# A change to a kernel

A Trainium2 kernel in raw Bass. Each change is traced through the code before it is run; then its result is given, and at the end why.

## The inputs

From the reference program:

~~~python
D_MODEL = 2048
BATCH = 1
SEQ = 256
DEPTH = 1
PLE_DIM = 256
EPS = 1e-6
N_HEADS_MLA = 16
Q_LORA = 512
KV_LORA = 512
QK_NOPE = 128
QK_ROPE = 64
V_DIM = 128
QK_DIM = QK_NOPE + QK_ROPE
ROPE_THETA = 10000.0
Q_BLOCK = 128
SSM_EXPAND = 2
D_INNER = SSM_EXPAND * D_MODEL
SSM_HEADDIM = 64
N_HEADS_SSM = D_INNER // SSM_HEADDIM
SSM_GROUPS = 8
HEADS_PER_GROUP = N_HEADS_SSM // SSM_GROUPS
D_STATE = 128
CONV_WIDTH = 4
CHUNK = 256
CONV_DIM = D_INNER + 2 * SSM_GROUPS * D_STATE
D_FF = ((8 * D_MODEL // 3 + 255) // 256) * 256
IN_SPLITS = (Q_LORA, KV_LORA, QK_ROPE, D_INNER, CONV_DIM, N_HEADS_SSM, D_MODEL, D_MODEL)
D_IN_PROJ = Q_LORA + KV_LORA + QK_ROPE + D_INNER + CONV_DIM + N_HEADS_SSM + 2 * D_MODEL
kernel_name = "hybrid_mla_ssd_gated_block"
~~~

The reference program's inputs, by name, type and shape:

~~~text
x: float32 [1, 256, 2048]
p: float32 [1, 1, 256, 256]
positions: int32 [1, 256]
mix_norm_pre: float32 [1, 2048]
mix_norm_post: float32 [1, 2048]
w_in: float32 [1, 2048, 15488]
q_norm: float32 [1, 512]
w_uq: float32 [1, 512, 3072]
kv_norm: float32 [1, 512]
w_ukv: float32 [1, 512, 4096]
conv_w: float32 [1, 4, 6144]
conv_b: float32 [1, 6144]
dt_bias: float32 [1, 64]
a_log: float32 [1, 64]
d_skip: float32 [1, 64]
ssm_norm: float32 [1, 4096]
w_attn_o: float32 [1, 2048, 2048]
w_ssm_o: float32 [1, 4096, 2048]
w_out: float32 [1, 2048, 2048]
ffn_norm_pre: float32 [1, 2048]
ffn_norm_post: float32 [1, 2048]
w_gate: float32 [1, 2048, 5632]
w_up: float32 [1, 2048, 5632]
w_down: float32 [1, 5632, 2048]
ple_norm_pre: float32 [1, 2048]
ple_norm_post: float32 [1, 2048]
w_ple_gate: float32 [1, 2048, 2048]
w_ple: float32 [1, 256, 2048]
~~~

## The kernel

This version passes the check below. Parts that the changes do not touch are left out, as marked.

~~~python
from contextlib import ExitStack
import numpy as np
import concourse.bass as bass
from concourse import mybir
F32 = mybir.dt.float32
F32R = mybir.dt.float32r
I32 = mybir.dt.int32
ALU = mybir.AluOpType
ACT = mybir.ActivationFunctionType
D_MODEL, SEQ, PLE_DIM, EPS = 2048, 256, 256, 1e-6
HEADS, Q_LORA, KV_LORA, NOPE, ROPE, VDIM = 16, 512, 512, 128, 64, 128
QK = NOPE + ROPE
# ... lines 13 to 28 left out
P = 128
KT = D_MODEL // P
NEG = -1.0e30
RING = 4
CHUNK = 1024
# ... lines 34 to 51 left out
V_MIXPRE, V_MIXPOST, V_FFPRE, V_FFPOST, V_PLPRE, V_PLPOST, V_QN, V_KVN = 0, 16, 32, 48, 64, 80, 96, 100
# ... lines 53 to 58 left out
def build(nc, x, p_in, positions, mix_norm_pre, mix_norm_post, w_in, q_norm, w_uq, kv_norm, w_ukv,
# ... lines 60 to 62 left out
    V, S, T = nc.vector, nc.scalar, nc.tensor
# ... lines 64 to 68 left out
    U0 = LO0 + RING * CHUNK * 4
# ... lines 70 to 75 left out
        at = [start]
# ... lines 77 to 85 left out
    ident, tri, ones, tri_ones = cst[:, 0:128], cst[:, 128:256], cst[:, 256:384], cst[:, 128:384]
# ... lines 87 to 95 left out
    kr, r_q, r_kv = keep[:, 0, :], keep[:, 1, :], keep[:, 2, :]
# ... lines 97 to 99 left out
    ssq = const("ssq", [P, 3, 2, 4])
    hss = const("hss", [P, 2, 2, 4])
    st = const("st", [P, 5, 4, 2])
    def at(name, shape, offset, dt=F32):
        return nc.alloc_sbuf_tensor_at(name, list(shape), dt, offset=offset)
# ... lines 105 to 139 left out
    sg = gated("sg", [P, 2, 512])
    prod = gated("prod", [P, 2, 512])
# ... lines 142 to 150 left out
    qp = attn("qp", [P, SEQ])
# ... lines 152 to 155 left out
    sc = attn("sc", [P, 2, 384])
    pt = attn("pt", [P, 2, 384])
    mx, nm, ls, rl = (attn(n, [P, 2, 2]) for n in ("mx", "nm", "ls", "rl"))
    junk = [at("junk_w", [P, 2, 512], G0), at("junk_d", [P, 2, 512], U0 + 4 * 2048),
            at("junk_g", [P, 2, 512], G0 + 10 * 2048)]
    dgr = at("dgr", [P, 2, P], G0 + 4 * 2048)
    wp = at("wp", [P, D_MODEL], U0)
    fg = at("fg", [P, 2, SEQ], T0)
    fu = at("fu", [P, 2, SEQ], T0 + 2048)
    gx = at("gx", [P, 2, SEQ], T0 + 4096)
    ux = at("ux", [P, 2, SEQ], T0 + 6144)
    p_tok = at("p_tok", [P, 2, PLE_DIM], U0 + 12 * 2048)
    pc = at("pc", [P, 2, 2, SEQ], U0 + 14 * 2048, F32R)
    ee = at("ee", [P, 2, D_MODEL], G0)
    ga = at("ga", [P, 2, 512], G0 + 8 * 2048)
    wpc = at("wpc", [P, D_MODEL], G0 + 12 * 2048)
    psum = nc.alloc_psum_tensor("acc", [P, 8, 512], F32)
# ... lines 173 to 178 stand in the diff
    CREDIT = {"sg_so": 1, "so_ev": 1, "sg_ao": 1, "ao_ev": 1, "ffg_ev": 1, "ffu_ev": 1, "ssm_lo": 1}
    ACCQ = (0, 1, 3, 4, 6)
    names = {}
    def sem(name):
        if name not in names:
            names[name] = nc.alloc_semaphore(name)
        return names[name]
# ... lines 186 to 197 left out
    def rope_dt(phase, it, c):
        return phase == "ssm" and isinstance(it, int) and it == 0 and c in RD_AT
    def first_x(it, c):
        return isinstance(it, int) and it == 0 and c in X_AT
    def source(phase, it, c):
        ds = bass.ds
        if phase in TURNS and isinstance(it, int):
# ... lines 205 to 264 left out
    def _(sp):
# ... lines 266 to 285 left out
        for phase, (per, its) in PHASES.items():
            if phase == "bc":
                continue
            def load(it, c):
# ... lines 290 to 297 left out
                for src in parts:
                    sp.dma_start(dst[:, :, o:o + src.shape[2]], src).then_inc(raw_in[slot], 16)
# ... lines 300 to 316 left out
    def _(pool):
# ... lines 318 to 331 left out
        pool.wait_ge(sem("ssm_lo"), GROUPS + CREDIT["ssm_lo"])
        pool.dma_start(pos_i[:, :], positions.partition_broadcast(P)).then_inc(sem("pos_in"), 16)
        pool.dma_start(rope_c[:, :], rope_in).then_inc(sem("rope_in"), 16)
        pool.wait_ge(sem("chunk_done"), BASE["wo"])
        for b in range(2):
            pool.dma_start(h[:, b, :], x.rearrange("(b p) d -> b p d", p=P)[b]).then_inc(sem("h_in"), 16)
        pool.dma_start(wp[:, :], mix_norm_post.partition_broadcast(P)).then_inc(sem("wp_in"), 16)
        pool.wait_ge(sem("chunk_done"), BASE["dn"])
        pool.dma_start(p_tok[:, :, :], p_in.rearrange("(b p) d -> p b d", p=P)).then_inc(sem("p_in"), 16)
        pool.dma_start(wp[:, :], ffn_norm_post.partition_broadcast(P)).then_inc(sem("wp_in"), 16)
        pool.wait_ge(sem("chunk_done"), BASE["pl"])
        pool.dma_start(wpc[:, :], ple_norm_post.partition_broadcast(P)).then_inc(sem("wpc_in"), 16)
    @block.tensor
    def _(pe):
        for name, n in CREDIT.items():
            pe.sem_inc(sem(name), n)
        def mm3(o, wh, wl, xh, xl, start, stop):
            T.matmul(o, wh, xh, start=start, stop=False, skip_group_check=True)
            T.matmul(o, wh, xl, start=False, stop=False, skip_group_check=True)
            return T.matmul(o, wl, xh, start=False, stop=stop, skip_group_check=True)
# ... lines 352 to 357 left out
        def chunk(phase, it, c, banks, src, kts, start, stop, cols=256):
            begin(phase, it, c)
            wh, wl = ring(c, cols)
# ... lines 361 to 371 left out
            last.then_inc(sem("chunk_done"), 1)
        def group(phase, it, c0, banks, src, k0=0, n=4, after=None):
# ... lines 374 to 386 left out
        for _ in range(14):
# ... lines 388 to 390 left out
        T.transpose(bank(7)[:, 0:16], rows[0:16, 0, :], cst[0:16, 0:16]).then_inc(sem("pv_mm"), 1)
# ... lines 392 to 400 left out
        for c_ in range(4):
# ... lines 402 to 409 left out
        def rope_dt_chunk(c_):
            begin("ssm", 0, c_)
            wh, wl = ring(c_, 128)
# ... lines 413 to 416 left out
            last.then_inc(sem("chunk_done"), 1)
# ... lines 418 to 423 left out
        def cum_sums():
# ... lines 425 to 427 left out
            T.matmul(bank(6)[:, 64:128], tri, da[:, 1, :], start=False, stop=True).then_inc(sem("cum_mm"), 1)
            T.matmul(bank(7)[0:64, 0:SEQ], da[:, 0, :], tri_ones, start=True, stop=False)
            T.matmul(bank(7)[0:64, P:SEQ], da[:, 1, :], tri, start=False, stop=True).then_inc(sem("cum_mm"), 1)
        def ssd_step(it, c_):
# ... lines 432 to 459 left out
            if c_ == 14:
                pe.wait_ge(sem("sq_sum"), it * 2)
                T.matmul(bank(7)[:, 0:256], ones, sq[:, 0, :], start=True, stop=True).then_inc(sem("ss_mm"), 1)
# ... lines 463 to 492 left out
        for c_ in range(16):
# ... lines 494 to 503 left out
        def by_tokens(phase, it, c, banks, src, k0, start, stop):
            begin(phase, it, c)
            wh, wl = ring(c, 512)
            for j in range(2):
                for blk, b in enumerate(banks):
                    t = slice(blk * P, blk * P + P)
                    x_hi, x_lo = src[:, k0 + j, 0, t], src[:, k0 + j, 1, t]
                    T.matmul(bank(b), x_hi, wh[:, j, :], start=start and j == 0, stop=False, skip_group_check=True)
                    T.matmul(bank(b), x_hi, wl[:, j, :], start=False, stop=False, skip_group_check=True)
                    last = T.matmul(bank(b), x_lo, wh[:, j, :], start=False, stop=stop and j == 1,
                                    skip_group_check=True)
            last.then_inc(sem("chunk_done"), 1)
# ... lines 516 to 521 left out
        def so_iter(it):
            head = isinstance(it, int)
            pe.wait_ge(sem("sg_so"), it + CREDIT["sg_so"])
# ... lines 525 to 528 left out
            pe.wait_ge(sem("so_ev"), it + CREDIT["so_ev"])
            for c_ in range(8, 24):
                if head and c_ == 8:
                    pe.wait_ge(sem("ssm_lo"), GROUPS - 1 + CREDIT["ssm_lo"])
                if head and c_ == 22:
                    pe.wait_ge(sem("ssm_lo"), GROUPS + CREDIT["ssm_lo"])
# ... lines 535 to 540 left out
        T.matmul(bank(4)[:, SEQ:2 * SEQ], dupk, kr[0:64, :], start=True, stop=True).then_inc(sem("krot_mm"), 1)
        pe.wait_ge(sem("rkv_ready"), 1)
        for blk in range(2):
# ... lines 544 to 547 left out
        def attn_rot(it):
            pe.wait_ge(sem("qp_ev"), it)
# ... lines 550 to 553 left out
            T.matmul(bank(6)[:, 0:SEQ], rotm, qp[:, :], start=True, stop=True).then_inc(sem("rot_mm"), 1)
        def attn_scores(it):
            pe.wait_ge(sem("kn_ev"), it)
# ... lines 557 to 561 left out
            for hd in range(2):
                for q, o, n in ((0, 0, 128), (1, 128, 256)):
                    t = slice(q * P, q * P + P)
                    T.matmul(bank(4 + hd)[:, o:o + n], qn[:, hd, t], kn[:, hd, 0:n], start=True, stop=False)
                    last = T.matmul(bank(4 + hd)[:, o:o + n], qr[:, hd, t], kpe[:, 0:n], start=False, stop=True)
                last.then_inc(sem("scores_mm"), 1)
        def attn_turn(it):
            for hd in range(2):
                pe.wait_ge(sem("pn"), it * 2 - 1 + hd)
                if hd == 1:
                    if isinstance(it, int) and it == 1:
# ... lines 573 to 575 left out
                for j in range(3):
                    last = T.transpose(bank(6 + hd)[:, j * P:j * P + P], sc[:, hd, j * P:j * P + P], ident)
                last.then_inc(sem("pt_mm"), 1)
        def attn_values(it):
            pe.wait_ge(sem("pt_ev"), it * 2)
            pe.wait_ge(sem("v_ev"), it)
            for hd in range(2):
                T.matmul(bank(7)[:, hd * SEQ:hd * SEQ + SEQ], vt[:, 0, hd, :], pt[:, hd, 0:256], start=hd == 0,
                         stop=False, skip_group_check=True)
                last = T.matmul(bank(7)[:, hd * SEQ + P:hd * SEQ + SEQ], vt[:, 1, hd, :], pt[:, hd, 256:384],
                                start=False, stop=hd == 1, skip_group_check=True)
            last.then_inc(sem("av_mm"), 1)
        def attn_main(it, c_):
            begin("at", it, c_)
            if c_ < 2:
# ... lines 591 to 597 stand in the diff
                wh, wl = ((w[:, c_ % RING, 0:768].rearrange("p (t n) -> p t n", n=2 * QK)) for w in (whi, wlo))
                for j in range(2):
                    kt = 2 * c_ + j
                    st, sp_ = kt == 0, kt == 3
                    x2 = (c[:, kt, 0, :], c[:, kt, 1, :])
                    for hd in range(2):
                        o = slice(hd * NOPE, hd * NOPE + NOPE)
# ... lines 605 to 613 stand in the diff
                    for hd in range(2):
                        o = slice(hd * NOPE, hd * NOPE + NOPE)
                        last = mm3(bank(3)[:, hd * SEQ:hd * SEQ + SEQ], wh[:, j, o], wl[:, j, o],
                                   c[:, 4 + j, 0, :], c[:, 4 + j, 1, :], j == 0 and hd == 0, j == 3 and hd == 1)
            else:
                if not (isinstance(it, int) and it == 0):
                    pe.wait_ge(sem("v_ev"), it)
                wh, wl = ring(c_, 256)
                for j in range(4):
                    for blk in range(2):
                        o, t = bank(1)[:, blk * SEQ:blk * SEQ + SEQ], slice(blk * P, blk * P + P)
                        for n_, (a_, w_) in enumerate(((0, wh), (0, wl), (1, wh))):
                            last = T.matmul(o, c[:, 4 + j, a_, t], w_[:, j, :],
                                            start=j == 0 and blk == 0 and n_ == 0,
                                            stop=j == 3 and n_ == 2 and blk == 1, skip_group_check=True)
            last.then_inc(sem("chunk_done"), 1)
        def attn_iter(it):
            attn_main(it, 0)
            if not (isinstance(it, int) and it == 1):
# ... lines 633 to 639 left out
        for c_ in range(4):
# ... lines 641 to 644 left out
        PAIR = ((0, 1), (2, 3))
        def mixed_turned(n):
# ... lines 647 to 649 left out
            for j in range(4):
                for blk in range(2):
                    o = j % 2 * SEQ + blk * P
                    last = T.transpose(bank(4 + j // 2)[:, o:o + P], prod[:, blk, j * P:j * P + P], ident)
            last.then_inc(sem("mt_mm"), 1)
        def ao_iter(it):
            if it == 0:
# ... lines 657 to 666 stand in the diff
                    attn_turn(8)
                if it and c_ == 3:
                    mixed_turned(it - 1)
# ... lines 670 to 679 stand in the diff
            ao_iter(it)
        for it in range(4):
            if it == 0:
                pe.wait_ge(sem("sg_ao"), 4 + CREDIT["sg_ao"])
            if it == 1:
                pe.wait_ge(sem("ao_ev"), 4 + CREDIT["ao_ev"])
            if it > 1:
                pe.wait_ge(sem("wo_ev"), 2 * it - 2)
                pe.wait_ge(sem("wo_sq"), 2 * it - 2)
# ... lines 689 to 695 stand in the diff
            pe.wait_ge(sem("h_new"), 8 * step + 2 * q + 2)
            if q >= 2:
                pe.wait_ge(sem("u_lo"), KT * (step + 1) + 4 * q - 4)
            b = H_BANKS[step][q % 2]
            for j in range(4):
                for blk in range(2):
                    kt = 4 * q + j
# ... lines 703 to 708 stand in the diff
            k, q = divmod(c_, 2)
# ... lines 710 to 716 stand in the diff
                for blk in range(2):
                    last = T.matmul(bank(6)[:, blk * P:blk * P + P], ones, dgr[:, blk, :], start=True, stop=True)
                last.then_inc(sem("r_row_mm"), 1)
        def ff_iter(it):
            if not isinstance(it, int):
                pe.wait_ge(sem("ffg_ev"), it + CREDIT["ffg_ev"])
            group("ff", it, 0, (4, 5) if isinstance(it, int) else (0, 1), u)
            pe.wait_ge(sem("ffu_ev"), it + CREDIT["ffu_ev"])
# ... lines 725 to 728 left out
        for n in range(4):
            for k in range(22):
                if n == 0 and k == 0:
                    pe.wait_ge(sem("ffg_ev"), 22 + CREDIT["ffg_ev"])
# ... lines 733 to 735 left out
                if n == 1 and k == 0:
                    pe.wait_ge(sem("ffu_ev"), 22 + CREDIT["ffu_ev"])
                if n > 1 and k == 0:
                    pe.wait_ge(sem("dn_ev"), 2 * n - 2)
                    pe.wait_ge(sem("dn_sq"), 2 * n - 2)
                if n == 1 and k == 2:
                    pe.wait_ge(sem("p_in"), 16)
                    for i in range(2):
                        for blk in range(2):
                            last = T.transpose(bank(4)[:, i * SEQ + blk * P:i * SEQ + blk * P + P],
                                               p_tok[:, blk, i * P:i * P + P], ident)
                    last.then_inc(sem("pt8_mm"), 1)
                by_tokens("dn", n // 2, n % 2 * 22 + k, PAIR[n % 2], g, 2 * k, k == 0, k == 21)
        def ple(c_):
            if c_ == 0:
                pe.wait_ge(sem("pc_lo"), 1)
                pe.wait_ge(sem("dn_ev"), 6)
# ... lines 753 to 755 left out
            by_tokens("pl", 0, c_, ((0, 1), (4, 5))[c_ % 2], pc, 0, True, True)
        def gate(n, c_):
# ... lines 758 to 763 left out
            by_tokens("pg", n, c_, ((0, 1), (4, 5))[n % 2], u, 2 * c_, c_ == 0, c_ == 7)
        ple(0)
        ple(1)
        h_turned(1, 0)
# ... lines 768 to 777 stand in the diff
    @block.scalar
    def _(act):
        S.preload_act_table_set("natural_log_exp_and_others")
# ... lines 781 to 786 left out
                act.wait_ge(sem("chunk_done"), num(phase, it, c) - RING + 1)
            S.activation(whi[:, slot, 0:w], raw[:, slot, 0:w], ACT.Copy).then_inc(sem("hi_ready"), 1)
        def group_end(phase, it, c_last):
            act.wait_ge(sem("chunk_done"), num(phase, it, c_last) + 1)
        def rstd(src, tmp, name, n):
            act.wait_ge(sem(name + "_ms"), n)
            S.activation(tmp, src, ACT.Ln).then_inc(sem(name + "_ln"), 1)
            act.wait_ge(sem(name + "_ln"), n)
            S.activation(tmp, tmp, ACT.Exp, scale=-0.5).then_inc(sem(name + "_r0"), 1)
        def x_square(b):
# ... lines 797 to 799 left out
            S.activation(sq_tok[:, 0:1024], x_tok[:, b, 0:1024], ACT.Square, accum_out=st0[:, b, 0:1]) \
# ... lines 801 to 806 left out
        for b in range(8):
            act.wait_ge(sem("xt_mm"), b + 1)
            for k in range(2):
                kt = 2 * b + k
                S.activation(u[:, kt, 0, :], bank(b)[:, k * SEQ:k * SEQ + SEQ], ACT.Identity,
                                 scale=pv[:, V_MIXPRE + kt:V_MIXPRE + kt + 1]).then_inc(sem("u_hi"), 1)
            if b in (0, 2, 4, 6):
                split("bc", 0, b // 2)
        def conv_first(it, tiles, banks):
            for t, b in zip(tiles, banks):
                S.activation(xs[:, t, :], bank(b)[:, 0:SEQ], ACT.Identity,
                                 scale=gp_main[:, 18 + t:19 + t], bias=gp_main[:, 24 + t:25 + t]) \
# ... lines 819 to 836 left out
        def ssm_side(it, c_):
            if c_ == 2:
                group_end("ssm", it - 1, 19)
                act.wait_ge(sem("ssm_lo"), it - 1 + CREDIT["ssm_lo"])
                S.activation(z[:, :, :], psum[:, 0:4, 0:SEQ], ACT.Silu).then_inc(sem("z_act"), 1)
# ... lines 842 to 846 left out
            if c_ == 14:
                act.wait_ge(sem("yz"), it * 4)
                S.activation(sq[:, :, :], z[:, :, :], ACT.Square).then_inc(sem("sq_ready"), 1)
            if c_ == 18:
# ... lines 851 to 853 left out
                S.activation(rs[:, 1, :], rs[:, 1, :], ACT.Exp, scale=-0.5).then_inc(sem("r0"), 1)
                act.wait_ge(sem("yn"), it * 4)
                S.activation(g[:, bass.ds(it * 4 - 4, 4), 0, :], z[:, :, :], ACT.Copy).then_inc(sem("ssm_hi"), 1)
        for c_ in range(20):
# ... lines 858 to 861 left out
            if c_ == 12:
# ... lines 863 to 867 left out
                S.activation(d_e[:, :, :], d_e[:, :, :], ACT.Exp, scale=-1.0).then_inc(sem("dt_exp"), 1)
# ... lines 869 to 877 left out
        def split_c(q):
# ... lines 879 to 887 left out
            S.activation(sqc, psum[:, b:b + 2, 0:SEQ], ACT.Square).then_inc(sem("c_sq"), 1)
        for c_ in range(20):
# ... lines 890 to 893 left out
        def so_gate(it):
            group_end("so", it, 7)
            act.wait_ge(sem("so_ev"), it + CREDIT["so_ev"])
            S.activation(sg[:, :, :], psum[:, 0:2, :], ACT.Sigmoid).then_inc(sem("sg_so"), 1)
        for c_ in range(4, 24):
            split("so", 0, c_)
            if c_ == 5:
# ... lines 901 to 903 left out
                for k, r in ((0, r_q), (1, r_kv)):
                    act.wait_ge(sem("qkv_ln"), k + 1)
                    S.activation(r, r, ACT.Exp, scale=-0.5).then_inc(sem("qkv_r0"), 1)
            if c_ == 10:
                act.wait_ge(sem("ssm_lo"), GROUPS + CREDIT["ssm_lo"])
# ... lines 909 to 918 left out
        def attn_side(it, c_):
            later = not (isinstance(it, int) and it == 1)
            if c_ == 0 and later:
                for hd in range(2):
                    act.wait_ge(sem("pt_mm"), it * 2 - 3 + hd)
                    if hd == 0 and not (isinstance(it, int) and it == 2):
# ... lines 925 to 930 left out
            if c_ == 3 and not (isinstance(it, int) and it > 8):
                for hd in range(2):
                    for q, o, n in ((0, 0, 128), (1, 128, 256)):
                        act.wait_ge(sem("smax"), it * 2 - 1 + hd)
                        S.activation(sc[:, hd, o:o + n], sc[:, hd, o:o + n], ACT.Exp,
                                     bias=nm[:, hd, q:q + 1], scale=SCALE,
                                     accum_out=ls[:, hd, q:q + 1]).then_inc(sem("pexp"), 1)
        for c_ in range(4):
            split("at", 0, c_)
        for c_ in range(4):
# ... lines 941 to 943 left out
            for c_ in range(4):
                split("at", it, c_)
                attn_side(it, c_)
# ... lines 947 to 953 stand in the diff
        for it in range(4):
            for c_ in range(16):
                split("ao", it, c_)
# ... lines 957 to 967 left out
                    ao_gate(it)
        def post_squares(phase, step, n, last_chunk, b):
            group_end(phase, *last_chunk)
# ... lines 971 to 977 stand in the diff
        def u_high(step, q, w):
            act.wait_ge(sem("ht_mm"), 4 * step + q + 1)
            b = H_BANKS[step][q % 2]
            for j in range(4):
                kt = 4 * q + j
                S.activation(u[:, kt, 0, :], bank(b + j // 2)[:, j % 2 * SEQ:j % 2 * SEQ + SEQ], ACT.Identity,
                             scale=pv[:, w + kt:w + kt + 1]).then_inc(sem("u_hi"), 1)
        def h_squares(step, q):
            for blk in range(2):
                if q:
                    act.wait_ge(sem("hsq"), 8 * step + 2 * q + blk - 1)
                S.activation(junk[2 * step][:, blk, :], h[:, blk, 512 * q:512 * q + 512], ACT.Square,
                             accum_out=hss[:, step, blk, q:q + 1]).then_inc(sem("hsq"), 1)
        for it in range(4):
            for c_ in range(8):
                split("wo", it, c_)
# ... lines 994 to 1011 stand in the diff
            group_end("ff", it, c_last)
            S.activation(gx[:, :, :], psum[:, b:b + 2, SEQ:2 * SEQ], ACT.Copy).then_inc(sem("gx_cp"), 1)
        def gate_act(it):
            act.wait_ge(sem("ffg_norm"), it + 1)
            S.activation(fg[:, :, :], fg[:, :, :], ACT.Silu).then_inc(sem("ff_act"), 1)
        def ff_side(it, c_):
            if c_ == 2:
                group_end("ff", it - 1, 7)
                S.activation(ux[:, :, :], psum[:, 2:4, SEQ:2 * SEQ], ACT.Copy).then_inc(sem("ux_cp"), 1)
# ... lines 1021 to 1023 left out
            if c_ == 6:
                gate_half(it, 3, 4 if isinstance(it, int) and it == 1 else 0)
            if c_ == 7:
                gate_act(it)
        rstd(st[:, 1, 1, :], st[:, 1, 2, :], "hn", 1)
        for c_ in range(8):
# ... lines 1030 to 1056 left out
        for c_ in range(3):
# ... lines 1058 to 1078 left out
        rstd(st[:, 3, 1, :], st[:, 3, 2, :], "hn", 2)
        split("pg", 0, 7)
        def gate_act(n):
            group_end("pg", n, 7)
            if n == 0:
                act.wait_ge(sem("pg_r"), 1)
            for blk in range(2):
                if n:
                    act.wait_ge(sem("pg_e"), 2 * n + blk - 1)
                S.activation(ga[:, blk, :], bank(n % 2 * 4 + blk), ACT.Sigmoid,
                             scale=st[:, 3, 3, blk:blk + 1]).then_inc(sem("pg_act"), 1)
        def e_squares(n):
            for blk in range(2):
                act.wait_ge(sem("pg_e"), 2 * n + blk + 1)
                if n:
                    act.wait_ge(sem("pg_sq"), 2 * n + blk - 1)
                S.activation(junk[2][:, blk, :], ee[:, blk, 512 * n:512 * n + 512], ACT.Square,
                             accum_out=ssq[:, 2, blk, n:n + 1]).then_inc(sem("pg_sq"), 1)
        act.wait_ge(sem("hsq"), 16)
        for n in range(1, 4):
            for c_ in range(8):
                split("pg", n, c_)
                if c_ == 2:
                    gate_act(n - 1)
                if c_ == 4:
# ... lines 1104 to 1110 stand in the diff
        def split(phase, it, c):
            slot, w = c % RING, width(phase, it, c)
            dve.wait_ge(sem("hi_ready"), num(phase, it, c) + 1)
# ... lines 1114 to 1116 left out
            dve.wait_ge(sem("chunk_done"), num(phase, it, c_last) + 1)
# ... lines 1118 to 1124 left out
        def newton(ms, r0, tmp, final, dst=None):
            link(V.tensor_tensor(tmp, r0, r0, ALU.mult))
            link(V.scalar_tensor_tensor(tmp, tmp, -0.5, ms, ALU.mult, ALU.mult))
            ins = V.scalar_tensor_tensor(tmp if dst is None else dst, tmp, 1.5, r0, ALU.add, ALU.mult)
            if final:
                ins.then_inc(sem(final), 1)
            else:
                link(ins)
        V.memset(warm[:, :], 0.0).then_inc(sem("warm_set"), 1)
        for b in range(2):
# ... lines 1135 to 1145 left out
            V.tensor_scalar(dg[:, b, :], ident, st0[:, b, 4:5], None, ALU.mult).then_inc(sem("dg_ready"), 1)
# ... lines 1147 to 1150 left out
            dve.wait_ge(sem("u_hi"), 2 * b + 2)
# ... lines 1152 to 1247 left out
        def y_gate(it, p):
# ... lines 1249 to 1251 left out
            V.scalar_tensor_tensor(yb[:, p % 2, :], xs[:, p, :], gp_side[:, 4 + p:5 + p],
                                       bank(7 - p % 2)[:, 0:SEQ], ALU.mult, ALU.add).then_inc(sem("y_skip"), 1)
            dve.wait_ge(sem("y_skip"), it * 4 - 3 + p)
            V.tensor_tensor(z[:, p, :], z[:, p, :], yb[:, p % 2, :], ALU.mult).then_inc(sem("yz"), 1)
        def ssm_side(it, c_):
# ... lines 1257 to 1294 left out
            if c_ == 15:
                dve.wait_ge(sem("sq_ready"), it)
                V.tensor_tensor(sq[:, 0:2, :], sq[:, 0:2, :], sq[:, 2:4, :], ALU.add).then_inc(sem("sq_sum"), 1)
                dve.wait_ge(sem("sq_sum"), it * 2 - 1)
                V.tensor_tensor(sq[:, 0, :], sq[:, 0, :], sq[:, 1, :], ALU.add).then_inc(sem("sq_sum"), 1)
# ... lines 1300 to 1321 left out
        for c_ in range(20):
# ... lines 1323 to 1344 left out
        def split_c(q):
# ... lines 1346 to 1354 left out
            if q % 2 == 0:
                V.tensor_tensor(acc, sqc[:, 0, :], sqc[:, 1, :], ALU.add).then_inc(sem("accq"), 1)
            else:
                V.tensor_tensor(acc, acc, sqc[:, 0, :], ALU.add).then_inc(sem("accq"), 1)
                dve.wait_ge(sem("accq"), ACCQ[q] + 1)
                V.tensor_tensor(acc, acc, sqc[:, 1, :], ALU.add).then_inc(sem("accq"), 1)
        for c_ in range(20):
# ... lines 1362 to 1365 left out
        def so_evac(it):
            group_end("so", it, 23)
            dve.wait_ge(sem("sg_so"), it + 1 + CREDIT["sg_so"])
            V.tensor_tensor(m[:, :, bass.ds(it * 512, 512)], psum[:, 2:4, :], sg[:, :, :], ALU.mult) \
                .then_inc(sem("so_ev"), 1)
# ... lines 1371 to 1384 left out
        for c_ in range(4, 24):
# ... lines 1386 to 1418 left out
        def keys(it):
# ... lines 1420 to 1422 left out
            V.tensor_tensor(kn[:, :, :], bank(3).rearrange("p (a s) -> p a s", a=2), both(r_kv), ALU.mult) \
                .then_inc(sem("kn_ev"), 1)
        def values(it):
# ... lines 1426 to 1428 left out
            V.tensor_tensor(vt[:, :, :, :], bank(1).rearrange("p (b a n) -> p b a n", b=2, a=2),
                            rkv_tok[:, :].unsqueeze(2).unsqueeze(3).to_broadcast([P, 2, 2, VDIM]), ALU.mult) \
                .then_inc(sem("v_ev"), 1)
        def rotate(it):
            dve.wait_ge(sem("rot_mm"), it)
            V.tensor_tensor(rt[:, 0, :], qp[:, :], cos[:, :], ALU.mult).then_inc(sem("rope_t"), 1)
# ... lines 1435 to 1438 left out
            for hd in range(2):
                half = slice(64 * hd, 64 * hd + 64)
                V.tensor_tensor(qr[half, hd, :], rt[half, 0, :], rt[half, 1, :], ALU.add) \
                    .then_inc(sem("rope_done"), 1)
        def attn_max(it):
            for hd in range(2):
                dve.wait_ge(sem("scores_mm"), it * 2 - 1 + hd)
                V.memset(pad[:, :], 0.0)
                for q, o, n in ((0, 0, 128), (1, 128, 256)):
                    V.tensor_tensor_reduce(out=sc[:, hd, o:o + n], in0=bank(4 + hd)[:, o:o + n],
                                               in1=mask_a[:, o:o + n], scale=1.0, scalar=-3.0e38,
                                               op0=ALU.add, op1=ALU.max, accum_out=mx[:, hd, q:q + 1]) \
# ... lines 1451 to 1459 left out
                V.tensor_scalar(sc[:, hd, 128:384], sc[:, hd, 128:384], rl[:, hd, 1:2], None, ALU.mult) \
                    .then_inc(sem("pn"), 1)
        def queries(it):
# ... lines 1463 to 1469 stand in the diff
            if c_ == 0:
                keys(it)
            if c_ == 1:
                if isinstance(it, int) and it == 8:
# ... lines 1474 to 1478 left out
            if c_ == 2:
                attn_max(it)
                if not (isinstance(it, int) and it == 1):
# ... lines 1482 to 1484 left out
        for c_ in range(4):
            split("at", 0, c_)
            if c_ == 0:
# ... lines 1488 to 1491 left out
                link(V.tensor_tensor(kpe[:, :], kpe[:, :], a_s[:, :], ALU.add))
# ... lines 1493 to 1499 left out
        for c_ in range(4):
# ... lines 1501 to 1509 left out
                    queries(it)
        def ao_evac(n):
            group_end("ao", n, 15)
# ... lines 1513 to 1519 stand in the diff
        def ao_rest(n):
            dve.wait_ge(sem("ao_hi"), n + 1)
            tiles = slice(16 + 4 * n, 20 + 4 * n)
            V.tensor_tensor(g[:, tiles, 1, :], turned(4), g[:, tiles, 0, :].bitcast(F32), ALU.subtract) \
                .then_inc(sem("ao_lo"), 1)
        for it in range(4):
            for c_ in range(16):
                split("ao", it, c_)
# ... lines 1528 to 1536 left out
                    ao_evac(it - 1)
                if it and c_ == 8:
                    ao_rest(it - 1)
        def post_weight(phase, n, last_chunk, b):
# ... lines 1541 to 1547 stand in the diff
        for it in range(4):
            for c_ in range(8):
                split("wo", it, c_)
                if it == 0 and c_ == 2:
                    ao_evac(3)
                if it == 0 and c_ == 5:
                    ao_rest(3)
# ... lines 1555 to 1570 stand in the diff
                V.scalar_tensor_tensor(h[:, blk, cols], m[:, blk, cols], st[:, 2 * step, 3, blk:blk + 1],
                                       h[:, blk, cols], ALU.mult, ALU.add).then_inc(sem("h_new"), 1)
        def u_low(step, q, w):
            dve.wait_ge(sem("u_hi"), KT * (step + 1) + 4 * q + 4)
            b = H_BANKS[step][q % 2]
            for j in range(4):
                kt = 4 * q + j
                V.scalar_tensor_tensor(u[:, kt, 1, :], bank(b + j // 2)[:, j % 2 * SEQ:j % 2 * SEQ + SEQ],
                                       pv[:, w + kt:w + kt + 1], u[:, kt, 0, :].bitcast(F32),
# ... lines 1580 to 1603 stand in the diff
        split("ff", 0, 6)
        split("ff", 0, 7)
        hidden_norm(1, None)
        for blk in range(2):
            last = V.tensor_scalar(dgr[:, blk, :], ident, st[:, 1, 3, blk:blk + 1], None, ALU.mult)
# ... lines 1609 to 1612 left out
        def gate_out(it, c_last, b):
            dve.wait_ge(sem("gx_cp"), it + 1)
            V.tensor_tensor(fg[:, :, :], psum[:, b:b + 2, 0:SEQ], gx[:, :, :], ALU.add).then_inc(sem("ffg_ev"), 1)
            dve.wait_ge(sem("ffg_ev"), it + 1 + CREDIT["ffg_ev"])
            V.tensor_tensor(fg[:, :, :], fg[:, :, :], both(keep[:, 2, :]), ALU.mult).then_inc(sem("ffg_norm"), 1)
        def ff_side(it, c_):
            if c_ == 6:
                gate_out(it, 3, 4 if isinstance(it, int) and it == 1 else 0)
            if c_ == 2:
                dve.wait_ge(sem("ux_cp"), it)
                V.tensor_tensor(fu[:, :, :], psum[:, 2:4, 0:SEQ], ux[:, :, :], ALU.add).then_inc(sem("ffu_ev"), 1)
                dve.wait_ge(sem("ffu_ev"), it + CREDIT["ffu_ev"])
# ... lines 1625 to 1633 left out
        for c_ in range(8):
# ... lines 1635 to 1643 left out
        for n in range(4):
            for k in range(22):
                split("dn", n // 2, n % 2 * 22 + k)
# ... lines 1647 to 1650 left out
                if n and k == 2:
                    post_weight("dn", n - 1, ((n - 1) // 2, (n - 1) % 2 * 22 + 21), n % 2 * 2 ^ 2)
                if n == 1 and k == 7:
                    dve.wait_ge(sem("pc_hi"), 1)
                    V.tensor_tensor(pc[:, :, 1, :], bank(4)[:, :].rearrange("p (k s) -> p k s", k=2),
# ... lines 1656 to 1674 stand in the diff
        u_low(1, 3, V_PLPRE)
        split("pg", 0, 5)
        split("pg", 0, 6)
        hidden_norm(2, "pg_r")
        split("pg", 0, 7)
        def gated_part(n):
            cols = slice(512 * n, 512 * n + 512)
            for blk in range(2):
                dve.wait_ge(sem("pg_act"), 2 * n + blk + 1)
                V.tensor_tensor(ee[:, blk, cols], ee[:, blk, cols], ga[:, blk, :], ALU.mult) \
                    .then_inc(sem("pg_e"), 1)
        def weighted_part(n):
            cols = slice(512 * n, 512 * n + 512)
            dve.wait_ge(sem("pg_e"), 2 * n + 2)
            V.tensor_tensor(m[:, :, cols], ee[:, :, cols], wpc[:, cols].unsqueeze(1).to_broadcast([P, 2, 512]),
                            ALU.mult).then_inc(sem("pg_w"), 1)
        for n in range(1, 4):
            for c_ in range(8):
                split("pg", n, c_)
                if c_ == 3:
                    gated_part(n - 1)
                if n == 1 and c_ == 5:
                    dve.wait_ge(sem("wpc_in"), 16)
# ... lines 1698 to 1707 stand in the diff
                                       ALU.mult, ALU.add).then_inc(sem("out_ready"), 1)
    ctx.close()
INPUTS = ["x", "p", "positions", "mix_norm_pre", "mix_norm_post", "w_in", "q_norm", "w_uq", "kv_norm", "w_ukv",
# ... lines 1711 to 1744 left out
~~~

## The check

Each version is built for the chip and then run in the instruction-level simulator with its race detector on. The run must end, and the outputs must be finite and agree with the reference within bounds. A version can fail by a data race, a semaphore race, a deadlock, NaN or inf, wrong values, a read of memory that it has not written, or a refusal by the build. The simulator fills memory that was never written with NaN and refuses most reads of bytes that still belong to an earlier tile.

## Change 1, to the kernel above

~~~diff
--- before.py
+++ after.py
@@ -173,6 +173,8 @@
     def bank(b):
         return psum[:, b, :]
     H_BANKS = ((4, 6), (6, 2))
+    def q_rot_bank(it):
+        return 7 if isinstance(it, int) and it == 0 else 2
     def turned(b):
         return psum[:, b:b + 2, :].rearrange("p b (t s) -> p (b t) s", t=2)
     cum_dram = nc.dram_tensor("cum_scratch", [HEADS_SSM, SEQ], F32, kind="Internal").ap()
@@ -591,7 +593,6 @@
                 if c_ == 0:
                     if isinstance(it, int) and it == 0:
                         pe.wait_ge(sem("sg_so"), 4 + CREDIT["sg_so"])
-                        pe.wait_ge(sem("so_ev"), 4 + CREDIT["so_ev"])
                         pe.wait_ge(sem("rkvt_ev"), 1)
                     else:
                         pe.wait_ge(sem("q_ev"), it)
@@ -605,9 +606,11 @@
                         mm3(bank(0)[:, hd * SEQ:hd * SEQ + SEQ], wh[:, j, o], wl[:, j, o], *x2,
                             st and hd == 0, sp_ and hd == 1)
                     o = slice(2 * NOPE, 2 * QK)
-                    last = mm3(bank(2)[:, 0:SEQ], wh[:, j, o], wl[:, j, o], *x2, st, sp_)
+                    last = mm3(bank(q_rot_bank(it))[:, 0:SEQ], wh[:, j, o], wl[:, j, o], *x2, st, sp_)
             elif c_ == 2:
-                if not (isinstance(it, int) and it == 0):
+                if isinstance(it, int) and it == 0:
+                    pe.wait_ge(sem("so_ev"), 4 + CREDIT["so_ev"])
+                else:
                     pe.wait_ge(sem("kn_ev"), it)
                 wh, wl = ring(c_, 256)
                 for j in range(4):
@@ -657,10 +660,10 @@
                 pe.wait_ge(sem("q_ev"), 8)
                 attn_values(7)
                 attn_rot(8)
-                pe.wait_ge(sem("v_ev"), 8)
+                pe.wait_ge(sem("kn_ev"), 8)
             pe.wait_ge(sem("sg_ao"), it + CREDIT["sg_ao"])
             for c_ in range(8):
-                by_tokens("ao", it, c_, (0, 1), u, 2 * c_, c_ == 0, c_ == 7)
+                by_tokens("ao", it, c_, (2, 3), u, 2 * c_, c_ == 0, c_ == 7)
                 if it == 0 and c_ == 1:
                     attn_scores(8)
                 if it == 0 and c_ == 6:
@@ -670,10 +673,11 @@
             pe.wait_ge(sem("ao_ev"), it + CREDIT["ao_ev"])
             for c_ in range(8, 16):
                 if it == 0 and c_ == 8:
+                    pe.wait_ge(sem("v_ev"), 8)
                     pe.wait_ge(sem("o_lo"), 7)
                 if it == 0 and c_ == 15:
                     pe.wait_ge(sem("o_lo"), 8)
-                by_tokens("ao", it, c_, (2, 3), g, 2 * c_ - 16, c_ == 8, c_ == 15)
+                by_tokens("ao", it, c_, (0, 1), g, 2 * c_ - 16, c_ == 8, c_ == 15)
                 if it == 0 and c_ == 9:
                     attn_values(8)
         for it in range(4):
@@ -689,7 +693,7 @@
             for c_ in range(8):
                 if it == 0:
                     pe.wait_ge(sem("ao_lo"), c_ // 2 + 1)
-                by_tokens("wo", it, c_, PAIR[it % 2], g, 16 + 2 * c_, c_ == 0, c_ == 7)
+                by_tokens("wo", it, c_, PAIR[1 - it % 2], g, 16 + 2 * c_, c_ == 0, c_ == 7)
                 if it == 0 and c_ == 2:
                     mixed_turned(3)
         def h_turned(step, q):
@@ -703,6 +707,8 @@
                     o = j % 2 * SEQ + blk * P
                     last = T.transpose(bank(b + j // 2)[:, o:o + P], h[:, blk, kt * P:kt * P + P], ident)
             last.then_inc(sem("ht_mm"), 1)
+        for _ in range(16):
+            T.matmul(bank(7)[:, 0:P], ident, ident, start=True, stop=True)
         h_turned(0, 0)
         h_turned(0, 1)
         for c_ in range(8):
@@ -710,7 +716,7 @@
             if q == 0:
                 pe.wait_ge(sem("u_lo"), KT + 4 * k + 4)
             chunk("ff", 0, c_, PAIR[q], u, range(4 * k, 4 * k + 4), k == 0, k == 3)
-            if c_ in (1, 3):
+            if c_ in (0, 2):
                 h_turned(0, 2 + c_ // 2)
             if c_ == 6:
                 pe.wait_ge(sem("r_diag"), 1)
@@ -768,10 +774,11 @@
         ple(2)
         h_turned(1, 1)
         ple(3)
+        h_turned(1, 2)
         for c_ in range(8):
             gate(0, c_)
-            if c_ in (1, 3):
-                h_turned(1, 2 + c_ // 2)
+            if c_ == 1:
+                h_turned(1, 3)
         for n in range(1, 4):
             for c_ in range(8):
                 gate(n, c_)
@@ -947,7 +954,7 @@
         def ao_gate(it):
             group_end("ao", it, 7)
             act.wait_ge(sem("ao_ev"), it + CREDIT["ao_ev"])
-            S.activation(sg[:, :, :], psum[:, 0:2, :], ACT.Sigmoid).then_inc(sem("sg_ao"), 1)
+            S.activation(sg[:, :, :], psum[:, 2:4, :], ACT.Sigmoid).then_inc(sem("sg_ao"), 1)
         def ao_hi(n):
             act.wait_ge(sem("mt_mm"), n + 1)
             S.activation(g[:, 16 + 4 * n:20 + 4 * n, 0, :], turned(4), ACT.Copy).then_inc(sem("ao_hi"), 1)
@@ -971,7 +978,7 @@
             for blk in range(2):
                 if n:
                     act.wait_ge(sem(phase + "_sq"), 2 * n + blk - 1)
-                if blk == 1:
+                if blk == 1 and n < 3:
                     act.wait_ge(sem(phase + "_ev"), 2 * n + 1)
                 S.activation(junk[step][:, blk, :], bank(b + blk), ACT.Square,
                              accum_out=ssq[:, step, blk, n:n + 1]).then_inc(sem(phase + "_sq"), 1)
@@ -994,18 +1001,19 @@
                 if it == 0 and c_ == 5:
                     ao_hi(3)
                 if it and c_ == 2:
-                    post_squares("wo", 0, it - 1, (it - 1, 7), it % 2 * 2 ^ 2)
+                    post_squares("wo", 0, it - 1, (it - 1, 7), it % 2 * 2)
         S.preload_act_table_set("natural_log_exp_and_others")
         for c_ in range(3):
             split("ff", 0, c_)
-        post_squares("wo", 0, 3, (3, 7), 2)
+        post_squares("wo", 0, 3, (3, 7), 0)
         rstd(st[:, 0, 1, :], st[:, 0, 2, :], "tot", 1)
         split("ff", 0, 3)
-        act.wait_ge(sem("wo_sq"), 8)
         for q in range(4):
             u_high(0, q, V_FFPRE)
             if q:
                 split("ff", 0, 3 + q)
+            if q == 0:
+                act.wait_ge(sem("wo_sq"), 8)
             h_squares(0, q)
         split("ff", 0, 7)
         def gate_half(it, c_last, b):
@@ -1104,7 +1112,10 @@
                     e_squares(n - 1)
         gate_act(3)
         S.preload_act_table_set("natural_log_exp_and_others")
-        e_squares(3)
+        act.wait_ge(sem("pg_e"), 7)
+        act.wait_ge(sem("pg_sq"), 5)
+        S.activation(junk[2][:, 0, :], ee[:, 0, 1536:2048], ACT.Square, accum_out=ssq[:, 2, 0, 3:4]) \
+            .then_inc(sem("pg_sq"), 1)
         rstd(st[:, 4, 1, :], st[:, 4, 2, :], "tot", 3)
     @block.vector
     def _(dve):
@@ -1463,7 +1474,7 @@
             group_end("at", it, 1)
             if not (isinstance(it, int) and it == 0):
                 dve.wait_ge(sem("scores_mm"), it * 2)
-            V.tensor_tensor(qp[:, :], bank(2)[:, 0:SEQ], r_q, ALU.mult).then_inc(sem("qp_ev"), 1)
+            V.tensor_tensor(qp[:, :], bank(q_rot_bank(it))[:, 0:SEQ], r_q, ALU.mult).then_inc(sem("qp_ev"), 1)
             V.tensor_tensor(qn[:, :, :], bank(0)[:, :].rearrange("p (a n) -> p a n", a=2), both(r_q), ALU.mult) \
                 .then_inc(sem("q_ev"), 1)
         def attn_side(it, c_):
@@ -1513,7 +1524,7 @@
             dve.wait_ge(sem("sg_ao"), n + 1 + CREDIT["sg_ao"])
             if n:
                 dve.wait_ge(sem("mt_mm"), n)
-            V.tensor_tensor(prod[:, :, :], psum[:, 2:4, :], sg[:, :, :], ALU.mult).then_inc(sem("ao_ev"), 1)
+            V.tensor_tensor(prod[:, :, :], psum[:, 0:2, :], sg[:, :, :], ALU.mult).then_inc(sem("ao_ev"), 1)
             dve.wait_ge(sem("ao_ev"), n + 1 + CREDIT["ao_ev"])
             V.tensor_tensor(prod[:, :, :], prod[:, :, :], m[:, :, 512 * n:512 * n + 512], ALU.add) \
                 .then_inc(sem("mixed"), 1)
@@ -1541,7 +1552,7 @@
             group_end(phase, *last_chunk)
             cols = slice(512 * n, 512 * n + 512)
             for blk in (1, 0):
-                if blk == 0:
+                if blk == 0 and n < 3:
                     dve.wait_ge(sem(phase + "_sq"), 2 * n + 1)
                 V.tensor_tensor(m[:, blk, cols], bank(b + blk), wp[:, cols], ALU.mult) \
                     .then_inc(sem(phase + "_ev"), 1)
@@ -1555,16 +1566,21 @@
                 if it == 1 and c_ == 2:
                     dve.wait_ge(sem("wp_in"), 16)
                 if it and c_ == 2:
-                    post_weight("wo", it - 1, (it - 1, 7), it % 2 * 2 ^ 2)
-        def mean_square(k, sums, name):
+                    post_weight("wo", it - 1, (it - 1, 7), it % 2 * 2)
+        def rstd(k, sums, name, n, final):
             link(V.tensor_reduce(out=st[:, k, 0, :], in_=sums, axis=mybir.AxisListType.X, op=ALU.add))
             V.tensor_scalar(st[:, k, 1, :], st[:, k, 0, :], 1.0 / D_MODEL, EPS, ALU.mult, ALU.add) \
                 .then_inc(sem(name + "_ms"), 1)
-        def total(n, step, phase):
+            dve.wait_ge(sem(name + "_r0"), n)
+            newton(st[:, k, 1, :], st[:, k, 2, :], st[:, k, 3, :], final)
+        def last_square(phase, step, src):
+            dve.wait_ge(sem(phase + "_sq"), 6)
+            V.tensor_tensor_reduce(out=junk[step][:, 1, :], in0=src, in1=src, scale=1.0, scalar=0.0,
+                                   op0=ALU.mult, op1=ALU.add, accum_out=ssq[:, step, 1, 3:4]) \
+                .then_inc(sem(phase + "_sq"), 1)
+        def total(step, phase):
             dve.wait_ge(sem(phase + "_sq"), 8)
-            mean_square(2 * step, ssq[:, step, :, :], "tot")
-            dve.wait_ge(sem("tot_r0"), n)
-            newton(st[:, 2 * step, 1, :], st[:, 2 * step, 2, :], st[:, 2 * step, 3, :], None)
+            rstd(2 * step, ssq[:, step, :, :], "tot", step + 1, None)
         def add_quarter(step, q):
             cols = slice(512 * q, 512 * q + 512)
             for blk in range(2):
@@ -1580,24 +1596,22 @@
                                        ALU.mult, ALU.subtract).then_inc(sem("u_lo"), 1)
         def hidden_norm(n, final):
             dve.wait_ge(sem("hsq"), 8 * n)
-            k = 2 * n - 1
-            mean_square(k, hss[:, n - 1, :, :], "hn")
-            dve.wait_ge(sem("hn_r0"), n)
-            newton(st[:, k, 1, :], st[:, k, 2, :], st[:, k, 3, :], final)
+            rstd(2 * n - 1, hss[:, n - 1, :, :], "hn", n, final)
         for c_ in range(3):
             split("ff", 0, c_)
-        post_weight("wo", 3, (3, 7), 2)
-        total(1, 0, "wo")
-        dve.wait_ge(sem("wo_ev"), 8)
+        total(0, "wo")
+        dve.wait_ge(sem("wo_ev"), 6)
         dve.wait_ge(sem("h_in"), 32)
         add_quarter(0, 0)
         split("ff", 0, 3)
         add_quarter(0, 1)
+        post_weight("wo", 3, (3, 7), 0)
         u_low(0, 0, V_FFPRE)
         add_quarter(0, 2)
         u_low(0, 1, V_FFPRE)
+        dve.wait_ge(sem("wo_ev"), 8)
+        add_quarter(0, 3)
         split("ff", 0, 4)
-        add_quarter(0, 3)
         u_low(0, 2, V_FFPRE)
         split("ff", 0, 5)
         u_low(0, 3, V_FFPRE)
@@ -1656,19 +1670,20 @@
                                     pc[:, :, 0, :].bitcast(F32), ALU.subtract).then_inc(sem("pc_lo"), 1)
         for c_ in range(3):
             split("pl", 0, c_)
-        post_weight("dn", 3, (1, 43), 2)
-        total(2, 1, "dn")
-        dve.wait_ge(sem("dn_ev"), 8)
+        total(1, "dn")
+        dve.wait_ge(sem("dn_ev"), 6)
         add_quarter(1, 0)
         split("pl", 0, 3)
+        post_weight("dn", 3, (1, 43), 2)
         add_quarter(1, 1)
         split("pg", 0, 0)
         u_low(1, 0, V_PLPRE)
         add_quarter(1, 2)
         split("pg", 0, 1)
         u_low(1, 1, V_PLPRE)
+        dve.wait_ge(sem("dn_ev"), 8)
+        add_quarter(1, 3)
         split("pg", 0, 2)
-        add_quarter(1, 3)
         split("pg", 0, 3)
         u_low(1, 2, V_PLPRE)
         split("pg", 0, 4)
@@ -1698,10 +1713,15 @@
                 if c_ == 5:
                     weighted_part(n - 1)
         gated_part(3)
-        weighted_part(3)
-        total(3, 2, "pg")
-        dve.wait_ge(sem("pg_w"), 4)
+        dve.wait_ge(sem("pg_e"), 8)
+        last_square("pg", 2, ee[:, 1, 1536:2048])
+        total(2, "pg")
         for q in range(4):
+            if q == 0:
+                dve.wait_ge(sem("pg_w"), 3)
+            if q == 3:
+                weighted_part(3)
+                dve.wait_ge(sem("pg_w"), 4)
             cols = slice(512 * q, 512 * q + 512)
             for blk in range(2):
                 V.scalar_tensor_tensor(m[:, blk, cols], m[:, blk, cols], st[:, 4, 3, blk:blk + 1], h[:, blk, cols],
~~~

### Trace

1. Hunks in order.
- `q_rot_bank` is a helper: bank 7 for trip 0, otherwise 2.
- `attn_main` c_ 0 drops the `so_ev` wait. Trip 0 rotary queries go to bank 7, and c_ 2 gains the `so_ev` wait.
- `ao_iter`: gate to banks 2,3 and second part to 0,1. `v_ev` 8 becomes `kn_ev` 8, with `v_ev` 8 moved to c_ 8.
- `wo` banks become `PAIR[1 - it % 2]`.
- 16 matmuls are added on bank 7, and `h_turned` calls move earlier in both steps.
- ACT: sigmoid reads 2:4. The `_ev` wait is dropped for n = 3, `wo` bases change, `wo_sq` 8 moves, and the last `pg` square is halved.
- DVE: `queries` bank, `ao_evac` on 0:2, and the `_sq` wait dropped for n = 3. `rstd`, `last_square` and `total` are rewritten, `post_weight` 3 and `add_quarter` are reordered, and the final loop changes.

2. Trip 0 of attention. Is bank 0 free without `so_ev`? `so_gate` reads banks 0,1 and `sg_so` 4 plus credit remains. `so_evac` reads 2,3. Chunks 0 and 1 now write only banks 0 and 7. Bank 3 is first written at c_ 2, after the moved `so_ev` wait, and trip 1 writes bank 2 later on PE. DVE still reaches `so_evac(3)`, since it was needed even earlier before.

3. Bank 7 before that write: the SSM output reads of `bank(7 - p % 2)` precede `ssm_lo`, awaited in `so_iter`. The place where the `rkv` token result sits is left out, but `rkvt_ev` is still awaited. Afterwards, `attn_turn(1)` writes bank 7 for hd 1 after `pn`, which DVE issues after `queries(0)`. Writer and reader both call `q_rot_bank(0)`, so the address matches.

4. `ao` trip 0. Bank 2 is last read by `queries(7)` before its `q_ev`, giving 8, awaited. Bank 3 is read by `keys(8)`, giving `kn_ev` 8, awaited. Bank 0 is covered by `q_ev` 8 and bank 1 by `v_ev` 8 at c_ 8. Scores use 4,5 and turns and values use 6,7, so nothing overlaps.

5. `ao` trips 1 to 3: the gate waits `sg_ao` it + 1, the sigmoid that read 2,3. The second part waits `ao_ev` it + 1, the product that read 0,1. Both sides changed bank together.

6. `wo`: trips 0..3 use (2,3), (0,1), (2,3), (0,1). Trip 0 waits `sg_ao` 4 + credit (readers of 2,3); trip 1 waits `ao_ev` 4 + credit (readers of 0,1). Trip 2 waits counts of 2 and trip 3 counts of 4. Consumers at loop it = 1, 2, 3 use `it % 2 * 2` = 2, 0, 2 for n = 0, 1, 2, then 0 for n = 3. All agree.

7. Can ACT and DVE now meet in one bank at n = 3? ACT squares both blocks without waiting. DVE calls `total`, which waits `_sq` 8, before `post_weight(..., 3, ...)`. The reads of 0,1 (`wo`) and 2,3 (`dn`) are therefore ordered. ACT waits nothing from DVE there, so no cycle forms.

8. Does `ff` chunk 0 overwrite banks 0,1 while `post_weight("wo", 3, ..., 0)` reads them? PE waits `u_lo` = 16 + 4 = 20, raised by `u_low(0, 0)`, which DVE issues after `post_weight`. The Trainium skill's VectorE page makes that queue strict FIFO, with the next op starting only once the pipe has emptied. Its warning concerns same-engine read-after-write; this is an earlier read followed by a later signal. Bank 1 and bank 0 reads are thus over. Banks 2,3 had their readers finished by `wo_sq` 8 and earlier DVE work.

9. `add_quarter(0, 0..2)` reads m quarters 0..2, and `wo_ev` 6 covers them. Quarter 3 follows the `wo_ev` 8 wait. For `dn`, quarter 3 similarly follows `dn_ev` 8. `wp` is reloaded only after `chunk_done` BASE["dn"], later than the `wo` use.

10. Added matmuls: fp32 `ident` into bank 7, start and stop set, 128 columns, legal. The last attention reads of bank 7 end by `o_lo` 8, awaited at `ao` c_ 15. `h_turned(0, 1)` overwrites it later on the same PE queue.

11. Does moving `h_turned(0, 2)` after chunk 0 deadlock? It needs `h_new` 6 and `u_lo` 20. DVE supplies both with `u_low(0, 0)` and `add_quarter(0, 2)`. `h_turned(0, 3)` after chunk 2 needs `h_new` 8 and `u_lo` 24. DVE provides these before `split("ff", 0, 4)`. That split needs only chunk 0 done, and ACT reaches it after `u_high(0, 1)`. No loop.

12. Step 1: `h_turned(1, 1)` writes 2,3 after `h_new` 12, which follows `post_weight("dn", 3)`. `h_turned(1, 2)` needs `h_new` 14 and `u_lo` 36. DVE gets there through `split("pg", 0, 0)`, needing `pl` chunk 0, and `u_low(1, 0)`, needing turn 5. Neither needs a gate chunk. `h_turned(1, 3)` needs `h_new` 16 and `u_lo` 40, with only splits 0 and 1 before them. ACT lines 1058 to 1078 are left out; turns only come earlier for them.

13. `wo_sq` 8 after `u_high(0, 0)`: it protects `junk[0]`, first rewritten by `h_squares(0, 0)`, which still comes after it.

14. `pg_sq` now has two incrementing engines. Can DVE's increment meet ACT's wait of 5? DVE increments only after seeing 6, all from ACT's `e_squares(0..2)`. So 5 and 6 are reached by ACT alone. The wait of 8 needs six plus ACT's seventh and DVE's one, hence both.

15. `last_square` writes `junk[2][:, 1, :]`; ACT's last write there was increment 6, awaited. ACT's final write is to block 0, disjoint. `ee` block 1 is complete by `pg_e` 8. `accum_out` fills `ssq[:, 2, 1, 3:4]` with an add from 0, and both inputs are SBUF at the same partition.

16. `total(step, phase)`: `tot_r0` counts are 1, 2, 3 and k = 0, 2, 4, matching ACT's `st` slices. `hidden_norm` uses k = 1, 3. The DVE `rstd` is local to its block. Any left-out use of `mean_square` cannot be seen.

17. Final loop: q 0..2 read m quarters covered by `pg_w` 3. At q = 3 `weighted_part(3)` writes quarter 3, then `pg_w` 4 is awaited. `out_ready` still rises twice per quarter.

18. Weighing: no fault was found. The riskiest new access is `ff` chunk 0 over banks 0,1, closed by `u_lo` 20 from a DVE op queued behind `post_weight`. Next is the two-engine `pg_sq`, closed by the DVE wait of 6. The forecast is a pass, with some doubt from left-out lines.

Verdict before the run: it passes the check (chance of passing: 83 in 100).

### Result

The version failed with a data race.

~~~text
RaceCondition: Single-core race (core 0)
WRITE(u_67) without proper synchronization with prior op READ(wp_127) which is DVE instruction #1310, but this WRITE is only synchronized with DVE instructions through #1306.
Prior Instruction I-10959 : DVE TensorTensor wait:S[chunk_done]>=404 out=[dt.float32@m_69_set+3584:[[4096, 128], [1, 512]]] in=[dt.float32@acc_set+512:[[4096, 128], [1, 512]], dt.float32@wp_127_set+1536:[[2048, 128], [1, 512]]] op=AluOpType.mult  update:S[wo_ev]++1
Current Instruction I-8944 : ACT Activation out=[dt.float32r@u_67_set+1536:[[8192, 128], [1, 256]]] in=[dt.float32@acc_set+2816:[[4096, 128], [1, 256]], 0, dt.float32@pv_50_set+35:[[104, 128], [1, 1]], 0] func=ActivationFunctionType.Identity  update:S[u_hi]++1
~~~

## Trying a fix

The write is `u_high(0, 0, V_FFPRE)` at kt 3: `pv_50_set+35` is 32 + 3, and `u_67_set+1536` is 3 * 512. The prior read is block 1 of `post_weight("wo", 3, ...)`, on bank 1 and `wp_127_set+1536`. The pair implies that `u` starts at `U0` with `wp`, so kt 3 covers the fourth quarter of `wp`. The turn behind `u_high` waits only for `h_new` 2, which `add_quarter(0, 0)` gives; moving `post_weight` below `add_quarter(0, 1)` lost the order. ACT needs all eight `wo_ev` before kt 3. A wait there keeps the early quarters. The `dn` step has the same slip: `h_new` 10 precedes its `post_weight`. One wait by step in `u_high` mends both, likely including the left-out step-1 call; `post_weight` goes before `split("pl", 0, 3)` so that this wait cannot depend on that ACT split.

~~~diff
--- before.py
+++ after.py
@@ -988,4 +988,6 @@
             for j in range(4):
                 kt = 4 * q + j
+                if kt == 3:
+                    act.wait_ge(sem(("wo_ev", "dn_ev")[step]), 8)
                 S.activation(u[:, kt, 0, :], bank(b + j // 2)[:, j % 2 * SEQ:j % 2 * SEQ + SEQ], ACT.Identity,
                              scale=pv[:, w + kt:w + kt + 1]).then_inc(sem("u_hi"), 1)
@@ -1674,6 +1676,6 @@
         dve.wait_ge(sem("dn_ev"), 6)
         add_quarter(1, 0)
+        post_weight("dn", 3, (1, 43), 2)
         split("pl", 0, 3)
-        post_weight("dn", 3, (1, 43), 2)
         add_quarter(1, 1)
         split("pg", 0, 0)
~~~

Count 8 comes only after both fourth-quarter reads of `wp`, so kt 3 is safe in both steps. In step 0 DVE reaches `post_weight` through `split("ff", 0, 3)`, whose ACT half precedes `u_high`. In step 1 it follows `add_quarter(1, 0)` directly. Neither wait closes a cycle. `wp` quarters 0 to 2 are read before the first `h_new`. The remaining doubt is a second fault hidden later, in the earlier turns or in `pg_sq` shared by two engines. Chance of passing: 82 in 100.

The patched version passed the check.

The pass confirms that ACT's wait for eight counts before `kt` 3 closes the reported race; the patched version was not run on a chip. It cures the fault and keeps the early quarters. Its price is that ACT holds `kt` 3 and what follows it until the last weighting has read `wp`. The `dn` wait and the move above `split("pl", 0, 3)` rest partly on left-out ACT lines, a guess, and no run tested them alone.

## Why change 1 failed

The rule comes from code and message: bytes that two buffers share may be overwritten by another engine only after a signal that follows the last read. In the passing kernel `post_weight("wo", 3, (3, 7), 2)` and a `wo_ev` 8 wait stood before the first `h_new`. The Trainium skill's overview page calls unsynced concurrent access a real hazard, so a chip could multiply by overwritten weights; not run.

The trace in hindsight. Step 9 missed the fault. Its sentence "`wp` is reloaded only after `chunk_done` BASE["dn"], later than the `wo` use" holds, but the step took the DMA reload for the only write to those bytes. `wp = at("wp", [P, D_MODEL], U0)` is 8192 bytes at a base shared with other buffers, and `wp` is loaded only after `chunk_done` BASE["wo"], when the `ao` chunks have finished with `u`. That points to the alias, though the line that places `u` is left out.

Step 8 asked the right kind of question, but only for PSUM banks against PE. It also credited strict FIFO to the VectorE page; the TensorE and PSUM pages of the Trainium skill state it. The VectorE page also adds that a next op that is not held starts before the pipe has emptied.

Step 12 passed over the same hazard in the `dn` step, where the fault is likely too. In the patched version the `dn_ev` 8 wait in `u_high` covers it, if the left-out step-1 lines call that function.

Step 18 therefore found no fault where one stood, having ranked only the PSUM banks and `pg_sq`.

To carry over. When a read is moved behind a signal that used to follow it, list every buffer the read touches, find what shares its bytes by address, and check that each write to them by another engine is ordered, directly or through other waits, after that read.
